# Two-layer transformer: stick-breaking attention, top-k sparse attention, convolutional gated MLPs

A Trainium2 kernel in raw Bass, and a series of changes to it. Each change is traced through the code, then its result is given.

The sync queue streams the weights in pieces of 1024 columns through the four-slot ring `raw`; the scalar engine rounds each piece into `w_hi`, the vector engine puts the remainder into `w_lo`, and the tensor engine multiplies both, ordered by `raw_full`, `hi_ready`, `lo_ready` and `piece_used`. The residual stays in `xres`, its scaled high and low halves in `xg`, and `stat`, `root` and `recip` produce the reciprocal root-mean-square `rs` for norms `m` = 0 to 3. Layer 0 attention walks eight head pairs in twelve slots each, layer 1 attention selects keys by a top-k search, and each layer ends with an MLP of eleven up-projection groups. Counting semaphores order every hand-over between engines. Pool stores the first twelve output tiles on `stored`, and the sync queue stores the last four on `tail_stored`.

## The inputs

The reference program's inputs, by name, type and shape:

~~~text
x: float32 [1, 256, 2048]
attn_norm_g: float32 [2, 2048]
ffn_norm_g: float32 [2, 2048]
sb_w_qkv: float32 [1, 2048, 6144]
sb_w_o: float32 [1, 2048, 2048]
dsa_w_in: float32 [1, 2048, 5264]
dsa_q_norm_g: float32 [1, 128]
dsa_k_norm_g: float32 [1, 128]
dsa_ik_norm_g: float32 [1, 128]
dsa_w_o: float32 [1, 2048, 2048]
ffn_w_up: float32 [2, 2048, 11264]
ffn_conv_w: float32 [2, 3, 11264]
ffn_conv_b: float32 [2, 11264]
ffn_w_down: float32 [2, 5632, 2048]
~~~

## The kernel

This version passes the check below. Parts that the changes do not touch are left out, as marked.

~~~python
from contextlib import ExitStack
import numpy as np
import concourse.bass as bass
from concourse import mybir
F32 = mybir.dt.float32
F32R = mybir.dt.float32r
ALU = mybir.AluOpType
ACT = mybir.ActivationFunctionType
AX = mybir.AxisListType
P = 128
D = 2048
T = 256
KT = D // P
FF = 5632
FT = FF // P
NH = 16
PAIRS = NH // 2
KVH = 4
TOPK = min(256, T // 4)
TI = TOPK
TOPK_STEPS = 2 * (2 + 2 * (TOPK // 8) - 1 + 8)
EPS = 1e-6
ATT_SCALE = float(P) ** -0.5
WI_SCALE = float(P) ** -0.5 * float(NH) ** -0.5
BIG = 1e30
PIECE = 1024
RING = 4
QKV0 = PAIRS * 12
WO = 4 * 8
UPG = FF // 512
UP = UPG * 16
DN = 4 * (FT // 2)
# ... lines 33 to 39 left out
BASE_WO = (QKV0, L1_Q + 4 * PAIRS)
NPIECES = BASE_WO[1] + WO + UP + DN
GROUPS = 4 + 2 * UPG + 4
V_GAIN = 0
V_CONV = 4 * KT
V_DSA = V_CONV + 2 * UPG * 32
NV = V_DSA + 3
C_TRI, C_ONE, C_AVG, C_ID, C_SBM, C_CM, C_COS, C_SIN = 0, 128, 256, 384, 512, 640, 1024, 1280
NC = 1536
ZN = 2 * (T + P)
Z1 = 2 * T
def build(nc, x_in, w_all, vecs_in, consts_in, out):
    with ExitStack() as ctx:
        def sb(name, shape, dt=F32, to=ctx):
            return to.enter_context(nc.sbuf_tensor(name, shape, dt))
        def sem(name):
            return ctx.enter_context(nc.semaphore(name))
        psum = ctx.enter_context(nc.psum_tensor("psum", [P, 8, 512], F32))
        raw = sb("raw", [P, RING, PIECE])
        w_hi = sb("w_hi", [P, RING, PIECE], F32R)
        w_lo = sb("w_lo", [P, RING, PIECE], F32R)
        xres = sb("xres", [P, KT, T])
        xg = sb("xg", [P, KT, 2 * T], F32R)
        vecs = sb("vecs", [P, 1104])
        avg_d = sb("avg_d", [P, P])
        rs = sb("rs", [P, 272])
        part = sb("part", [P, 4, T])
        upad = sb("upad", [P, 4, 264])
        conv = sb("conv", [P, 4, T])
        gates = sb("gates", [P, 4, T])
        with ExitStack() as mlp:
            hid = sb("hid", [P, FT, 2 * T], F32R, mlp)
        att_ctx = ctx.enter_context(ExitStack())
        att = sb("att", [P, NH, 2 * T], F32R, att_ctx)
        cst = sb("cst", [P, NC], F32, att_ctx)
        idr = sb("idr", [P, P], F32R, att_ctx)
        with ExitStack() as l0:
            sbm_r = sb("sbm_r", [P, P], F32R, l0)
            rsq = sb("rsq", [P, T], F32, l0)
# ... lines 79 to 119 left out
        rope_s = sb("rope_s", [P, 3, T], F32, l1)
        wi_t = sb("wi_t", [P, T], F32, l1)
        wi_s = sb("wi_s", [P, 2, NH], F32, l1)
        rcs = sb("rcs", [P, 2], F32, l1)
        raw_full = [sem(f"raw_full{s}") for s in range(RING)]
        hi_ready, lo_ready, piece_used = sem("hi_ready"), sem("lo_ready"), sem("piece_used")
        gains_in, vecs_in_s, avg_in, cst_in = sem("gains_loaded"), sem("vecs_loaded"), sem("avg_loaded"), sem("cst_loaded")
        x_loaded = [sem(f"x_loaded{g}") for g in range(4)]
        stored, pads_zero, ones_set, warm_set = sem("stored"), sem("pads_zero"), sem("ones_set"), sem("warm_set")
        xg_tile, col_done, tail_sum, tail_ready, tail_stored = sem("xg_tile"), sem("col_done"), sem("tail_sum"), sem("tail_ready"), sem("tail_stored")
        acc_free, b_copied = sem("acc_free"), sem("b_copied")
        x_ready, sq_ready, sqsum_ready, fold_ready = sem("x_ready"), sem("sq_ready"), sem("sqsum_ready"), sem("fold_ready")
        xhi_ready, xg_ready = sem("xhi_ready"), sem("xg_ready")
        stat_ready, root_ready, rs_ready = sem("stat_ready"), sem("root_ready"), sem("rs_ready")
        rsq_ready, id_ready = sem("rsq_ready"), sem("id_ready")
        ub_copied, up_scaled, tap0, tap1, tap2 = sem("ub_copied"), sem("up_scaled"), sem("tap0"), sem("tap1"), sem("tap2")
        silu_ready, gated, h_hi, h_ready = sem("silu_ready"), sem("gated"), sem("h_hi"), sem("h_ready")
        up_sum = sem("up_sum")
        qb_copied, kb_copied, q_sum, k_sum = sem("qb_copied"), sem("kb_copied"), sem("q_sum"), sem("k_sum")
# ... lines 139 to 160 left out
        THREE = ((0, 0), (0, 1), (1, 0))
        at, width = (0, 128), (128, 256)
        early_sq = gates[:, :, :], conv[:, :, :], part[:, :, :], upad[:, :, 2:T + 2]
        def f32(ap):
            return ap.bitcast(F32)
        def gain(m, tile):
            return vecs[:, bass.ds(V_GAIN + m * KT + tile, 1)]
        def times(i, n):
            return 0 if i is None else i * n
        block = ctx.enter_context(nc.Block())
        @block.sync
        def _(sp_q):
            for n in range(RING):
                sp_q.dma_start(raw[:, n, :], wg[:, n, :]).then_inc(raw_full[n], 16)
                sp_q.dma_start(xres[:, 4 * n:4 * n + 4, :], x_in[:, 4 * n:4 * n + 4, :]).then_inc(x_loaded[n], 16)
            sp_q.dma_start(avg_d[:, :], consts_in[:, NC:NC + P]).then_inc(avg_in, 16)
            loops = (NPIECES - RING) // RING
            with sp_q.Fori(0, loops) as i:
                for s in range(RING):
                    sp_q.wait_ge(lo_ready, i * RING + s + 1)
                    sp_q.dma_start(raw[:, s, :], wg[:, bass.ds(i * RING + RING + s, 1), :]).then_inc(raw_full[s], 16)
            for n in range(RING * (loops + 1), NPIECES):
                sp_q.wait_ge(lo_ready, n - RING + 1)
                sp_q.dma_start(raw[:, n % RING, :], wg[:, n, :]).then_inc(raw_full[n % RING], 16)
            for ct in range(4):
                sp_q.wait_ge(tail_ready, ct + 1)
                sp_q.dma_start(out[:, 12 + ct, :], xres[:, 12 + ct, :]).then_inc(tail_stored, 16)
            sp_q.wait_ge(tail_stored, 64)
        @block.gpsimd
        def _(pool):
            pool.memset(part[:, 0:2, :], 0.0).then_inc(warm_set, 1)
            pool.memset(upad[:, :, 0:2], 0.0).then_inc(pads_zero, 1)
            for g in range(3):
                pool.wait_ge(x_ready, 12 + g + 1)
                pool.dma_start(out[:, 4 * g:4 * g + 4, :], xres[:, 4 * g:4 * g + 4, :]).then_inc(stored, 16)
            pool.wait_ge(stored, 48)
        @block.scalar
        def _(act):
            def split(c, i=None, per=0):
                if c >= NPIECES:
                    return
                act.wait_ge(raw_full[c % RING], times(i, 16 * per // RING) + 16 * (c // RING + 1))
                if c >= RING or i is not None:
                    act.wait_ge(piece_used, times(i, per) + c - RING + 1)
                act.copy(w_hi[:, c % RING, :], raw[:, c % RING, :]).then_inc(hi_ready, 1)
            def norm(m, g):
                if m == 0:
                    split(g)
                    act.wait_ge(x_loaded[g], 16)
                else:
                    act.wait_ge(x_ready, 4 * (m - 1) + g + 1)
                for k in range(4):
                    act.activation(xg[:, 4 * g + k, 0:T], xres[:, 4 * g + k, :], ACT.Copy, scale=gain(m, 4 * g + k)).then_inc(xhi_ready, 1)
                if m:
                    if g > 1:
                        act.wait_ge(sqsum_ready, 3 * m + g - 1)
                    act.activation(conv[:, :, :] if g else gates[:, :, :], xres[:, 4 * g:4 * g + 4, :], ACT.Square).then_inc(sq_ready, 1)
            def root(m, bank):
                act.wait_ge(stat_ready, m + 1)
                act.activation(rs[:, 0:T + 2], psum[:, bank, 0:T + 2], ACT.Sqrt, bias=eps_ap).then_inc(root_ready, 1)
            def copy_b(group, bank0, last_piece):
                act.wait_ge(piece_used, last_piece + 1)
                if group:
                    act.wait_ge(x_ready, group)
                act.copy(part[:, :, :], psum[:, bank0:bank0 + 4, T:2 * T]).then_inc(b_copied, 1)
            def out_groups(base, per, m, e0=0, tail=None, head=None):
                for g in range(4):
                    for e in range(e0 if g == 0 else 0, per):
                        if head and g == 0:
                            head(e)
                        split(base + g * per + e + RING)
                        if tail and g == 0:
                            tail(e)
                        if g and e == 0 and m < 4:
                            norm(m, g - 1)
                    if m < 4 or g < 3:
                        copy_b(4 * (m - 1) + g, 4 * (g % 2), base + g * per + per - 1)
            eps_ap = vecs[:, NV:NV + 1]
            act.dma_start(vecs[:, 0:V_CONV], vecs_in[:, 0:V_CONV]).then_inc(gains_in, 16)
            act.preload_act_table_set("natural_log_exp_and_others")
            for g in range(4):
# ... lines 242 to 244 left out
            def l0_ab(j):
                act.wait_ge(la_ready, j + 1)
                if not isinstance(j, int) or j > 0:
                    act.wait_ge(a_ready, j)
                act.activation(aw[:, :], z_all, ACT.Exp).then_inc(aw_exp, 1)
                act.wait_ge(aw_exp, j + 1)
                if not isinstance(j, int) or j > 0:
                    act.wait_ge(o_ready, j)
                act.copy(aw_hl[:, 0, :], aw[:, :]).then_inc(aw_hi, 1)
            def l0_out(j):
                act.wait_ge(o_ready, j + 1)
                act.copy(att[:, bass.ds(2 * j, 2), 0:T], psum[:, 7, :].rearrange("p (h t) -> p h t", h=2)).then_inc(att_hi, 1)
            def l0_pair(j, i, per, first):
                for e in range(12):
                    split((0 if i is not None else 12 * j) + e + RING, i, per)
                    n0 = 12 * j
                    if e == 1 and not first:
                        l0_ab(j - 1)
                    if e == 0 and first:
                        act.dma_start(cst[:, :], consts_in[:, 0:NC]).then_inc(cst_in, 16)
                        act.dma_start(vecs[:, V_CONV:NV + 1], vecs_in[:, V_CONV:]).then_inc(vecs_in_s, 16)
                    if e < 2 and first:
                        for g in (2 * e, 2 * e + 1):
                            act.activation(early_sq[g], xres[:, 4 * g:4 * g + 4, :], ACT.Square).then_inc(sq_ready, 1)
                    if e == 4 and first:
                        act.wait_ge(cst_in, 16)
                        act.copy(idr[:, :], ident)
                        act.copy(tri_r[:, :], tri)
                        act.copy(neg_r[:, :], neg_one)
                        act.copy(sbm_r[:, :], cst[:, C_SBM:C_SBM + P]).then_inc(id_ready, 1)
                    if e == 6 and first:
                        act.wait_ge(vecs_in_s, 16)
                        root(0, 7)
                        act.preload_act_table_set("natural_log_exp_and_others")
# ... lines 279 to 285 left out
                    if e == 7:
                        act.wait_ge(piece_used, n0 + 8)
                        if not first:
                            act.wait_ge(k_ready, j)
                        act.copy(tk[:, :, :], psum[:, 2:4, T:2 * T]).then_inc(kb_copied, 1)
                    for at_e, scaled, src, dst, done in ((7 if first else 4, q_scaled, q0, q_hl, q_hi), (8, k_scaled, k0, k_hl, k_hi)):
                        if e == at_e:
                            act.wait_ge(scaled, j + 1)
                            if not first:
                                act.wait_ge(z_ready, j)
                            act.copy(dst[:, :, 0, :], src[:, :, :]).then_inc(done, 1)
                    if e == 10:
                        act.wait_ge(z_ready, j + 1)
                        if not first:
                            act.wait_ge(sp_sum, j)
                        act.activation(az[:, :], z_all, ACT.Abs).then_inc(az_ready, 1)
                        act.wait_ge(az_ready, j + 1)
                        act.activation(az[:, :], az[:, :], ACT.Exp, scale=-1.0).then_inc(e_ready, 1)
                        act.wait_ge(e_ready, j + 1)
                        act.activation(az[:, :], az[:, :], ACT.Ln, bias=1.0).then_inc(l_ready, 1)
                    if e == 11:
                        act.wait_ge(sp_sum, j + 1)
                        if not first:
                            act.wait_ge(la_ready, j)
                        act.copy(sp_hl[:, 0, :], sp[:, :]).then_inc(sp_hi, 1)
                        act.wait_ge(piece_used, n0 + 12)
                        if not first:
                            act.wait_ge(o_ready, j)
                        act.wait_ge(rs_ready, 1)
                        for st in range(2):
                            last = act.activation(v_hl[:, st, 0, :], psum[:, 4, st * T:(st + 1) * T], ACT.Copy, scale=rs[:, T + st:T + st + 1])
# ... lines 317 to 320 left out
            def l0_tail(e):
                if e == 1:
                    l0_ab(PAIRS - 1)
                if e == 3:
                    l0_out(PAIRS - 1)
            out_groups(BASE_WO[0], 8, 1, 0, l0_tail)
            def conv_scalars(layer, i, val, k, j):
                return vecs[:, bass.ds(V_CONV + layer * UPG * 32 + times(i, 32) + val * 16 + k * 4 + j, 1)]
            def up_slot(layer, i, e, base):
# ... lines 330 to 341 left out
                if e == 10:
                    act.wait_ge(tap2, u + 1)
                    act.activation(gates[:, :, :], conv[:, :, :], ACT.Silu).then_inc(silu_ready, 1)
                if e == 19:
                    act.wait_ge(gated, f + 1)
                    act.copy(hid[:, bass.ds(4 * i, 4), 0:T], gates[:, :, :]).then_inc(h_hi, 1)
            def mlp_layer(layer):
                base = BASE_WO[layer] + WO
                m = 1 + 2 * layer
                for e in range(7):
                    split(base + e + RING)
                    if e == 0:
                        norm(m, 3)
                    if e == 4:
                        root(m, 4)
                        act.preload_act_table_set("silu_and_others")
                with act.Fori(0, UPG) as i:
                    for e in range(7, 23):
                        split(base + e + RING, i, 16)
                        up_slot(layer, i, e, base)
                out_groups(base + UP, FT // 2, 2 + 2 * layer, 7)
            mlp_layer(0)
            act.dma_start(cst[:, :], consts_in[:, 0:NC]).then_inc(cst_in, 16)
            def evac_index(B, bank0, last_piece):
                act.wait_ge(piece_used, last_piece + 1)
                if not (isinstance(B, int) and B == 0):
                    act.wait_ge(qr_ready, B)
                n = T - TI
                act.copy(tu[:, :, TI:T], psum[:, bank0:bank0 + 2, n:2 * n]).then_inc(rb_copied, 1)
            def evac(B, bank0, nh, last_piece, nb):
                act.wait_ge(piece_used, last_piece + 1)
                act.wait_ge(qr_ready, B)
                act.copy(tu[:, 0:nh, :], psum[:, bank0:bank0 + nh, T:2 * T]).then_inc(rb_copied, 1)
                if nb is not None:
                    act.wait_ge(rb_u, nb + 1)
                    act.activation(usq[:, 0:nh, :], tu[:, 0:nh, :], ACT.Square).then_inc(rb_sq, 1)
            def norm_scale(nh, nb):
                act.wait_ge(ms_ready, nb + 1)
                act.activation(rsn[:, 0:nh, :], psum[:, 5, 0:nh * T].rearrange("p (h t) -> p h t", h=nh), ACT.Ln, bias=eps_ap).then_inc(ln_ready, 1)
                act.wait_ge(ln_ready, nb + 1)
                act.activation(rsn[:, 0:nh, :], rsn[:, 0:nh, :], ACT.Exp, scale=-0.5).then_inc(rsn_ready, 1)
            def relu(t):
                act.wait_ge(lg_ready, t + 1)
                act.wait_ge(sc_ready, t + 1)
                act.activation(rl[:, :, :], psum[:, 6:8, 0:384], ACT.Relu).then_inc(rl_ready, 1)
# ... lines 387 to 394 left out
            def prt_copy(t):
                act.wait_ge(tr_ready, t + 1)
                act.copy(prt[:, :, :], psum[:, 6:8, 0:384]).then_inc(pt_ready, 1)
            def out_hi(t):
                act.wait_ge(av_ready, t + 1)
                act.copy(att[:, bass.ds(2 * t, 2), 0:T], psum[:, 4, :].rearrange("p (h t) -> p h t", h=2)).then_inc(att_hi, 1)
            def set_v(g):
                act.copy(v_cur[:, :, :], v_all[:, :, bass.ds(g * P, P)]).then_inc(vcur_ready, 1)
# ... lines 403 to 457 left out
            def l1_head(e):
                if e == 0:
                    set_v(3)
                    exps(6)
                if e == 3:
                    exps(7)
# ... lines 464 to 476 left out
        def _(dve):
            def split(c, i=None, per=0):
                if c >= NPIECES:
                    return
                dve.wait_ge(hi_ready, times(i, per) + c + 1)
                dve.tensor_tensor(w_lo[:, c % RING, :], raw[:, c % RING, :], f32(w_hi[:, c % RING, :]), ALU.subtract).then_inc(lo_ready, 1)
            def fold(m):
                dve.wait_ge(sqsum_ready, 3 * m + 3)
                dve.tensor_tensor(gates[:, 0:2, :], gates[:, 0:2, :], gates[:, 2:4, :], ALU.add).then_inc(fold_ready, 1)
                dve.wait_ge(fold_ready, 2 * m + 1)
                dve.tensor_tensor(gates[:, 0, :], gates[:, 0, :], gates[:, 1, :], ALU.add).then_inc(fold_ready, 1)
            def norm(m, g):
                n = 4 * m + g
                if m == 0:
                    split(g)
                for k in range(4):
# ... lines 493 to 495 left out
                    if n == 0:
                        last.then_inc(xg_tile, 1)
                if n:
                    last.then_inc(xg_ready, 1)
                if m and g:
                    dve.wait_ge(sq_ready, n + 1)
                    if g > 1:
                        dve.wait_ge(sqsum_ready, 3 * m + g - 1)
                    dve.tensor_tensor(gates[:, :, :], gates[:, :, :], conv[:, :, :], ALU.add).then_inc(sqsum_ready, 1)
                if m and g == 3:
                    fold(m)
            def early_sums(g):
                dve.wait_ge(sq_ready, g + 1)
                if g > 1:
                    dve.wait_ge(sqsum_ready, g - 1)
                dve.tensor_tensor(gates[:, :, :], gates[:, :, :], early_sq[g], ALU.add).then_inc(sqsum_ready, 1)
            def recip(m):
                dve.wait_ge(root_ready, m + 1)
                dve.reciprocal(rs[:, 0:T + 2], rs[:, 0:T + 2]).then_inc(rs_ready, 1)
            def add_group(o, g, bank0):
                dve.wait_ge(b_copied, o + 1)
                dve.tensor_tensor(part[:, :, :], psum[:, bank0:bank0 + 4, 0:T], part[:, :, :], ALU.add).then_inc(acc_free, 1)
                dve.wait_ge(acc_free, GROUPS * (o // 8) + (4 + 2 * UPG) * (o // 4 % 2) + g + 1)
                dve.tensor_tensor(xres[:, 4 * g:4 * g + 4, :], xres[:, 4 * g:4 * g + 4, :], part[:, :, :], ALU.add).then_inc(x_ready, 1)
            def out_groups(base, per, m, e0=0, tail=None, head=None):
                for g in range(4):
                    for e in range(e0 if g == 0 else 0, per):
                        if head and g == 0:
                            head(e)
                        split(base + g * per + e + RING)
                        if tail and g == 0:
                            tail(e)
                        if g and e == 1 and m < 4:
                            norm(m, g - 1)
                    if m < 4 or g < 3:
                        add_group(4 * (m - 1) + g, g, 4 * (g % 2))
            def add_last():
                for ct in range(4):
                    dve.wait_ge(col_done, ct + 1)
                    dve.tensor_tensor(part[:, ct, :], psum[:, 4 + ct, 0:T], xres[:, 12 + ct, :], ALU.add).then_inc(tail_sum, 1)
                    dve.wait_ge(tail_sum, ct + 1)
                    dve.tensor_tensor(xres[:, 12 + ct, :], psum[:, 4 + ct, T:2 * T], part[:, ct, :], ALU.add).then_inc(tail_ready, 1)
            dve.wait_ge(gains_in, 16)
            for g in range(4):
                norm(0, g)
            def l0_out(j):
                dve.wait_ge(att_hi, j + 1)
                dst = att[:, bass.ds(2 * j, 2), :]
                dve.tensor_tensor(dst[:, :, T:2 * T], psum[:, 7, :].rearrange("p (h t) -> p h t", h=2), f32(dst[:, :, 0:T]),
                                  ALU.subtract).then_inc(att_ready, 1)
            def l0_aw_lo(j):
                dve.wait_ge(aw_hi, j + 1)
                dve.tensor_tensor(aw_hl[:, 1, :], aw[:, :], f32(aw_hl[:, 0, :]), ALU.subtract).then_inc(a_ready, 1)
            def over_heads(ap, n=2):
                return ap.unsqueeze(1).to_broadcast([P, n, T])
            def l0_pair(j, i, per, first):
                n0 = None if i is not None else 12 * j
                for e in range(12):
# ... lines 554 to 559 left out
                    if e == 6 and first:
                        recip(0)
                        dve.wait_ge(rs_ready, 1)
                        dve.tensor_scalar(rsq[:, :], rs[:, 0:T], ATT_SCALE, None, ALU.mult).then_inc(rsq_ready, 1)
                        dve.wait_ge(rsq_ready, 1)
                    if e == 1 and not first:
# ... lines 566 to 568 left out
                    for at_e, b_done, tmp, summed, scale, dst, done, bank in (
                            (3, qb_copied, tq, q_sum, rsq[:, :], q0, q_scaled, 0), (7, kb_copied, tk, k_sum, rs[:, 0:T], k0, k_scaled, 2)):
                        if e == at_e:
                            dve.wait_ge(b_done, j + 1)
                            dve.tensor_tensor(tmp[:, :, :], psum[:, bank:bank + 2, 0:T], tmp[:, :, :], ALU.add).then_inc(summed, 1)
                        if e == (6 if first and at_e == 3 else at_e):
                            dve.wait_ge(summed, j + 1)
                            dve.tensor_tensor(dst[:, :, :], tmp[:, :, :], over_heads(scale), ALU.mult).then_inc(done, 1)
                    for at_e, hi, src, dst, done in ((7 if first else 5, q_hi, q0, q_hl, q_ready), (8, k_hi, k0, k_hl, k_ready)):
                        if e == at_e:
                            dve.wait_ge(hi, j + 1)
                            dve.tensor_tensor(dst[:, :, 1, :], src[:, :, :], f32(dst[:, :, 0, :]), ALU.subtract).then_inc(done, 1)
                    if e == 11:
                        dve.wait_ge(l_ready, j + 1)
                        dve.scalar_tensor_tensor(out=sp[:, :], in0=z_all, scalar=0.0, in1=az[:, :],
                                                 op0=ALU.max, op1=ALU.add).then_inc(sp_sum, 1)
                    if e == 11:
                        dve.wait_ge(sp_hi, j + 1)
                        dve.tensor_tensor(sp_hl[:, 1, :], sp[:, :], f32(sp_hl[:, 0, :]), ALU.subtract).then_inc(sp_ready, 1)
                        dve.wait_ge(v_hi, j + 1)
                        for st in range(2):
                            last = dve.scalar_tensor_tensor(out=v_hl[:, st, 1, :], in0=psum[:, 4, st * T:(st + 1) * T], scalar=rs[:, T + st:T + st + 1],
                                                            in1=f32(v_hl[:, st, 0, :]), op0=ALU.mult, op1=ALU.subtract)
                        last.then_inc(v_ready, 1)
# ... lines 593 to 595 left out
            def l0_tail(e):
                if e == 1:
                    l0_aw_lo(PAIRS - 1)
                if e == 3:
                    l0_out(PAIRS - 1)
            out_groups(BASE_WO[0], 8, 1, 0, l0_tail)
            def conv_scalars(layer, i, val, k, j):
                return vecs[:, bass.ds(V_CONV + layer * UPG * 32 + times(i, 32) + val * 16 + k * 4 + j, 1)]
            def up_slot(layer, i, e):
# ... lines 605 to 607 left out
                if e in (7, 15):
                    dve.wait_ge(ub_copied, u + 1)
                    dve.tensor_tensor(part[:, :, :], psum[:, 4 * val:4 * val + 4, 0:T], part[:, :, :], ALU.add).then_inc(acc_free, 1)
                    dve.wait_ge(acc_free, GROUPS * layer + 4 + 2 * i + val + 1)
                    dve.tensor_tensor(upad[:, :, 2:T + 2], part[:, :, :], over_heads(rs[:, 0:T], 4), ALU.mult).then_inc(up_scaled, 1)
                if e in (9, 17):
                    dve.wait_ge(tap0, u + 1)
# ... lines 615 to 620 left out
                if e == 18:
                    dve.wait_ge(silu_ready, f + 1)
                    dve.tensor_tensor(gates[:, :, :], gates[:, :, :], conv[:, :, :], ALU.mult).then_inc(gated, 1)
                if e == 20:
                    dve.wait_ge(h_hi, f + 1)
                    dst = hid[:, bass.ds(4 * i, 4), :]
                    dve.tensor_tensor(dst[:, :, T:2 * T], gates[:, :, :], f32(dst[:, :, 0:T]), ALU.subtract).then_inc(h_ready, 1)
            def mlp_layer(layer):
                base = BASE_WO[layer] + WO
                m = 1 + 2 * layer
                if layer == 0:
                    dve.wait_ge(pads_zero, 1)
                    dve.wait_ge(vecs_in_s, 16)
                for e in range(7):
                    if e == 1:
                        norm(m, 3)
                    split(base + e + RING)
                    if e == 4:
                        recip(m)
                        dve.wait_ge(rs_ready, m + 1)
                with dve.Fori(0, UPG) as i:
                    for e in range(7, 23):
                        split(base + e + RING, i, 16)
                        up_slot(layer, i, e)
                out_groups(base + UP, FT // 2, 2 + 2 * layer, 7)
            mlp_layer(0)
            def evac_index(B, bank0):
                n = T - TI
                dve.wait_ge(rb_copied, B + 1)
                dve.tensor_tensor(tu[:, :, TI:T], psum[:, bank0:bank0 + 2, 0:n], tu[:, :, TI:T], ALU.add).then_inc(rb_sum, 1)
            def evac(B, bank0, nh, nb):
                dve.wait_ge(rb_copied, B + 1)
                dve.tensor_tensor(tu[:, 0:nh, :], psum[:, bank0:bank0 + nh, 0:T], tu[:, 0:nh, :], ALU.add).then_inc(rb_sum, 1)
                dve.wait_ge(rb_sum, B + 1)
                dve.tensor_tensor(tu[:, 0:nh, :], tu[:, 0:nh, :], over_heads(rs[:, 0:T], nh), ALU.mult).then_inc(rb_u, 1)
            def rope_index(B, after):
                n = T - TI
# ... lines 658 to 694 left out
            def add_scores(t):
                dve.wait_ge(rl_ready, t + 1)
                for h in range(2):
                    dve.wait_ge(sc_half if h else sc_ready, t + 1)
                    for th in range(2):
                        c = slice(at[th], at[th] + width[th])
                        last = dve.scalar_tensor_tensor(out=score[:, c], in0=rl[:, h, c], scalar=wi_s[:, th, bass.ds(2 * t + h, 1)],
                                                        in1=score[:, c], op0=ALU.mult, op1=ALU.add)
                    last.then_inc(sc_ready if h else sc_half, 1)
            step = [0]
            def both(op):
                for th in (1, 0):
                    if step[0] >= 2:
                        dve.wait_ge(topk_s, step[0] - 1)
                    op(th, slice(at[th], at[th] + width[th])).then_inc(topk_s, 1)
                    step[0] += 1
            def mask_scores():
                dve.wait_ge(sc_ready, PAIRS + 1)
                both(lambda th, c: dve.tensor_tensor(score[:, c], score[:, c], cmask[:, c], ALU.add))
                both(lambda th, c: dve.tensor_copy(work[:, c], score[:, c]))
            def top_rounds(lo, hi):
                for r in range(lo, hi):
                    both(lambda th, c: dve.max(top8[:, th, :], work[:, c]))
                    if r < TOPK // 8 - 1:
                        both(lambda th, c: dve.match_replace(work[:, c], top8[:, th, :], work[:, c], -3e38))
# ... lines 720 to 740 left out
            def normalise(t):
                dve.wait_ge(p_ready, t + 1)
                dve.reciprocal(rc[:, :, :], sums[:, :, :]).then_inc(rc_ready, 1)
                dve.wait_ge(rc_ready, t + 1)
                for h in range(2):
# ... lines 746 to 749 left out
            def out_lo(t):
                dve.wait_ge(att_hi, PAIRS + t + 1)
                dst = att[:, bass.ds(2 * t, 2), :]
                dve.tensor_tensor(dst[:, :, T:2 * T], psum[:, 4, :].rearrange("p (h t) -> p h t", h=2), f32(dst[:, :, 0:T]),
                                  ALU.subtract).then_inc(att_ready, 1)
# ... lines 755 to 779 left out
            for e in range(4):
                split(L1_KI + e + RING)
                if e == 0:
                    recip(2)
                    dve.wait_ge(rs_ready, 3)
                    dve.tensor_scalar(rcs[:, :], rs[:, T:T + 2], WI_SCALE, None, ALU.mult).then_inc(rcs_s, 1)
                    rope_prev(0, "qi")
                if e == 1:
# ... lines 788 to 823 left out
            def topk_a(e):
                if e == 0:
                    top_rounds(6, 8)
            def topk_b(e):
                if e == 0:
                    select(0)
            def topk_c(e):
                if e == 0:
                    select(1)
# ... lines 833 to 839 left out
            def l1_head(e):
                if e in (0, 3):
                    maxes(6 + e // 3)
                    normalise(6 + e // 3)
# ... lines 844 to 854 left out
        def _(pe):
            def mm(o, lhsT, rhs, start=False):
                return pe.matmul(o, lhsT, rhs, start=start, stop=True, skip_group_check=True)
            def proj(c, i, per, bank0, act_in, kts, k0_, cols, first, by_tile=False, by_col=False):
                pe.wait_ge(lo_ready, times(i, per) + c + 1)
                s = c % RING
                for ct in range(cols // P):
                    for kk in range(kts):
                        w = slice(kk * cols + ct * P, kk * cols + (ct + 1) * P)
                        k = k0_ + kk
                        if by_tile and ct == 0:
                            pe.wait_ge(xg_tile, kk + 1)
                        mm(psum[:, bank0 + ct, :], w_hi[:, s, w], act_in[:, k, :], first and kk == 0)
                        last = mm(psum[:, bank0 + ct, 0:T], w_lo[:, s, w], act_in[:, k, 0:T])
                    if by_col:
                        last.then_inc(col_done, 1)
                if not by_col:
                    last.then_inc(piece_used, 1)
# ... lines 873 to 884 left out
            def proj_tokens(c, i, per, places, kts, k0_, cols, first):
                pe.wait_ge(lo_ready, times(i, per) + c + 1)
                s = c % RING
                for kk in range(kts):
                    w = slice(kk * cols, (kk + 1) * cols)
                    for th in range(2):
                        k = k0_ + kk
                        new = first and kk == 0 and places[th][1]
                        x_hi, x_lo = xg[:, k, th * P:(th + 1) * P], xg[:, k, T + th * P:T + (th + 1) * P]
                        mm(places[th][0], x_hi, w_hi[:, s, w], new)
                        mm(places[th][0], x_hi, w_lo[:, s, w])
                        last = mm(places[th][0], x_lo, w_hi[:, s, w])
                last.then_inc(piece_used, 1)
            def stat(m, bank):
                pe.wait_ge(fold_ready, 2 * (m + 1))
                if m == 0:
                    pe.wait_ge(avg_in, 16)
                mm(psum[:, bank, 0:T], avg_d[:, :], gates[:, 0, :], True)
                for th in range(2):
                    last = mm(psum[:, bank, T + th:T + th + 1], gates[:, 0, th * P:(th + 1) * P], avg_d[:, 0:1])
                last.then_inc(stat_ready, 1)
            def settle(bank):
                for n in range(3):
                    mm(psum[:, bank, 0:P], xg[:, 0, 0:P], xg[:, 1, 0:P], True)
            def out_groups(base, layer, per, src, n0, ready, tail=None):
                for g in range(4):
                    n = GROUPS * layer + n0 + g
                    if g >= 2 or n0:
                        pe.wait_ge(acc_free, n - 1)
                    for e in range(per):
                        if g == 0:
                            ready(e)
                        final = layer and n0 and g == 3 and e == per - 1
                        proj(base + g * per + e, None, 0, 4 * (g % 2), src, 2, 2 * e, 512, e == 0, by_col=final)
                        if tail and g == 0:
                            tail(e)
            def l0_logits(j):
                pe.wait_ge(q_ready, j + 1)
                pe.wait_ge(k_ready, j + 1)
                if not (isinstance(j, int) and j == 0):
                    pe.wait_ge(a_ready, j)
                for h in range(2):
                    for n, (kp, qp) in enumerate(THREE):
                        new = h == 0 and n == 0
                        mm(psum[:, 5, h * T:(h + 1) * T], k_hl[:, h, kp, 0:P], q_hl[:, h, qp, :], new)
                        mm(psum[:, 6, h * P:(h + 1) * P], k_hl[:, h, kp, P:T], q_hl[:, h, qp, P:T], new)
                mask = sbm_r[:, :].unsqueeze(1).to_broadcast([P, 2, P])
                mm(psum[:, 5, :].rearrange("p (h t) -> p h t", h=2)[:, :, 0:P], idr[:, :], mask)
                mm(psum[:, 6, 0:T].rearrange("p (h t) -> p h t", h=2), idr[:, :], mask).then_inc(z_ready, 1)
            def l0_tri(j):
                pe.wait_ge(sp_ready, j + 1)
                late = psum[:, 5, :].rearrange("p (h t) -> p h t", h=2)[:, :, P:T]
                for part_ in range(2):
                    mm(psum[:, 5, :], tri_r[:, :], sp_hl[:, part_, 0:Z1])
                    mm(late, neg_r[:, :], sp_hl[:, part_, Z1:ZN].rearrange("p (h t) -> p h t", h=2))
                    for h in range(2):
                        last = mm(psum[:, 6, h * P:(h + 1) * P], tri_r[:, :], sp_hl[:, part_, Z1 + h * P:Z1 + (h + 1) * P])
                last.then_inc(la_ready, 1)
            def l0_av(j):
                pe.wait_ge(a_ready, j + 1)
                pe.wait_ge(v_ready, j + 1)
                if not (isinstance(j, int) and j == 0):
                    pe.wait_ge(att_ready, j)
                for h in range(2):
                    for n, (vp, ap) in enumerate(THREE):
                        mm(psum[:, 7, h * T:(h + 1) * T], v_hl[:, 0, vp, h * P:(h + 1) * P], aw_hl[:, ap, h * T:(h + 1) * T], h == 0 and n == 0)
                        last = mm(psum[:, 7, h * T + P:(h + 1) * T], v_hl[:, 1, vp, h * P:(h + 1) * P],
                                  aw_hl[:, ap, Z1 + h * P:Z1 + (h + 1) * P])
                last.then_inc(o_ready, 1)
            def l0_pair(j, i, per, first):
                c0 = 0 if i is not None else 12 * j
                for e in range(12):
# ... lines 957 to 961 left out
                    if kind < 2:
                        proj(c0 + e, i, per, 2 * kind, xg, 4, 4 * q, 256, q == 0, by_tile=first and e == 0)
                    else:
                        proj_tokens(c0 + e, i, per, ((psum[:, 4, 0:T], True), (psum[:, 4, T:2 * T], False)), 4, 4 * q, 256, q == 0)
                    if e == 1 and not first:
                        l0_tri(j - 1)
                    if e == 6 and first:
                        stat(0, 7)
                    if e == 3 and not first:
                        l0_av(j - 1)
                    if e == 10:
                        if first:
                            pe.wait_ge(id_ready, 1)
                        l0_logits(j)
            pe.wait_ge(warm_set, 1)
            for n in range(7):
                mm(psum[:, 7, 0:T], part[:, 0, 0:P], part[:, 1, :], True)
            l0_pair(0, None, 0, True)
            with pe.Fori(1, PAIRS) as i:
                l0_pair(i, i, 12, False)
            def l0_tail(e):
                if e == 1:
                    l0_tri(PAIRS - 1)
                if e == 3:
                    l0_av(PAIRS - 1)
                    settle(4)
            def wo0_ready(e):
                if e == 0:
                    pe.wait_ge(k_ready, PAIRS)
                pe.wait_ge(att_ready, e + 1)
            out_groups(BASE_WO[0], 0, 8, att, 0, wo0_ready, l0_tail)
            def up_body(layer, i, fi, base, m):
                for e in range(16):
                    if e % 8 == 0:
                        pe.wait_ge(acc_free, GROUPS * layer + 3 + 2 * i + e // 8)
                    if m is not None and e < 8 and e % 2 == 0:
                        pe.wait_ge(xg_ready, 4 * m + e // 2)
                    if m is not None and e == 8:
                        pe.wait_ge(root_ready, m + 1)
                    proj(base + e, fi, 16, 4 * (e // 8), xg, 2, 2 * (e % 8), 512, e % 8 == 0)
                    if m is not None and e == 4:
                        pe.wait_ge(acc_free, GROUPS * layer + 4)
                        stat(m, 4)
                        settle(5)
            def mlp_layer(layer):
                base = BASE_WO[layer] + WO
                up_body(layer, 0, None, base, 1 + 2 * layer)
                with pe.Fori(1, UPG) as i:
                    up_body(layer, i, i, base, None)
                out_groups(base + UP, layer, FT // 2, hid, 4 + 2 * UPG,
                           lambda e: pe.wait_ge(h_ready, UPG * layer + e // 2 + 1))
            mlp_layer(0)
            def mean_squares(nh, nb):
                pe.wait_ge(rb_sq, nb + 1)
                if not (isinstance(nb, int) and nb == 0):
                    pe.wait_ge(rsn_ready, nb)
                mm(psum[:, 5, 0:nh * T], avg_h, usq[:, 0:nh, :], True).then_inc(ms_ready, 1)
            def turn_wi():
                pe.wait_ge(wi_sum, 1)
                for th in range(2):
                    last = pe.transpose(psum[:, 4, th * P:(th + 1) * P], wi_t[:, th * P:(th + 1) * P], ident)
                last.then_inc(wi_turned, 1)
# ... lines 1024 to 1046 left out
            def transposes(t):
                pe.wait_ge(pn_ready, t + 1)
                for h in range(2):
                    for o, c in ((0, 0), (1, 1), (2, 2)):
                        last = pe.transpose(psum[:, 6 + h, o * P:(o + 1) * P], pr[:, h, c * P:(c + 1) * P], ident)
                last.then_inc(tr_ready, 1)
            def values(t, n_v):
# ... lines 1054 to 1057 left out
                mm(o, v_cur[:, 0, :], prt[:, :, 0:T], True)
                mm(o[:, :, P:T], v_cur[:, 1, :], prt[:, :, T:384]).then_inc(av_ready, 1)
            def block1(B, i, per, par, prev_nh, prev_nb, t_log, t_score, g_score, t_tr, n_v, base):
                if isinstance(B, int) and B == 9:
# ... lines 1062 to 1123 left out
            def wo1_ready(e):
                if e == 0:
                    pe.wait_ge(rb_sum, 19)
                pe.wait_ge(att_ready, PAIRS + e + 1)
            out_groups(BASE_WO[1], 1, 8, att, 0, wo1_ready, l1_tail)
            mlp_layer(1)
def _pieces(w, kts, cols):
    k, n = w.shape
    return w.reshape(k // (P * kts), kts, P, n // cols, cols).transpose(3, 0, 2, 1, 4).reshape(n // cols, k // (P * kts), P, PIECE)
# ... lines 1133 to 1149 left out
def kernel(x, attn_norm_g, ffn_norm_g, sb_w_qkv, sb_w_o, dsa_w_in, dsa_q_norm_g, dsa_k_norm_g, dsa_ik_norm_g, dsa_w_o,
# ... lines 1151 to 1161 left out
    def mlp(layer):
        up = a["up"][layer]
        both = np.concatenate([_pieces(up[:, :FF], 2, 512), _pieces(up[:, FF:], 2, 512)], axis=1)
        return flat(both, _pieces(a["dn"][layer], 2, 512))
# ... lines 1166 to 1185 left out
    aps = {n: nc.dram_tensor(n, v.shape, F32, kind="ExternalInput").ap() for n, v in ins.items()}
    out = nc.dram_tensor("out_t", (P, KT, T), F32, kind="ExternalOutput").ap()
# ... lines 1188 to 1192 left out
~~~

## The check

Each version is built for the chip and then run in the instruction-level simulator with its race detector on. The run must end, and the outputs must be finite and agree with the reference within bounds. A version can fail by a data race (a PSUM bank conflict among them), a semaphore race, a deadlock, NaN or inf, wrong values, a read of memory that it has not written, or a refusal by the build. The simulator fills memory that was never written with NaN and refuses most reads of bytes that still belong to an earlier tile.

## Change 1, to the kernel above

~~~diff
--- before.py
+++ after.py
@@ -60,11 +60,11 @@
         w_lo = sb("w_lo", [P, RING, PIECE], F32R)
         xres = sb("xres", [P, KT, T])
         xg = sb("xg", [P, KT, 2 * T], F32R)
-        vecs = sb("vecs", [P, 1104])
+        vecs = sb("vecs", [P, NV + 1])
         avg_d = sb("avg_d", [P, P])
-        rs = sb("rs", [P, 272])
+        rs = sb("rs", [P, T + 2])
         part = sb("part", [P, 4, T])
-        upad = sb("upad", [P, 4, 264])
+        upad = sb("upad", [P, 4, T + 2])
         conv = sb("conv", [P, 4, T])
         gates = sb("gates", [P, 4, T])
         with ExitStack() as mlp:
@@ -217,7 +217,7 @@
                     act.activation(conv[:, :, :] if g else gates[:, :, :], xres[:, 4 * g:4 * g + 4, :], ACT.Square).then_inc(sq_ready, 1)
             def root(m, bank):
                 act.wait_ge(stat_ready, m + 1)
-                act.activation(rs[:, 0:T + 2], psum[:, bank, 0:T + 2], ACT.Sqrt, bias=eps_ap).then_inc(root_ready, 1)
+                act.activation(rs[:, :], psum[:, bank, 0:T + 2], ACT.Sqrt, bias=eps_ap).then_inc(root_ready, 1)
             def copy_b(group, bank0, last_piece):
                 act.wait_ge(piece_used, last_piece + 1)
                 if group:
@@ -262,7 +262,7 @@
                         l0_ab(j - 1)
                     if e == 0 and first:
                         act.dma_start(cst[:, :], consts_in[:, 0:NC]).then_inc(cst_in, 16)
-                        act.dma_start(vecs[:, V_CONV:NV + 1], vecs_in[:, V_CONV:]).then_inc(vecs_in_s, 16)
+                        act.dma_start(vecs[:, V_CONV:], vecs_in[:, V_CONV:]).then_inc(vecs_in_s, 16)
                     if e < 2 and first:
                         for g in (2 * e, 2 * e + 1):
                             act.activation(early_sq[g], xres[:, 4 * g:4 * g + 4, :], ACT.Square).then_inc(sq_ready, 1)
@@ -294,7 +294,7 @@
                             if not first:
                                 act.wait_ge(z_ready, j)
                             act.copy(dst[:, :, 0, :], src[:, :, :]).then_inc(done, 1)
-                    if e == 10:
+                    if e == 9:
                         act.wait_ge(z_ready, j + 1)
                         if not first:
                             act.wait_ge(sp_sum, j)
@@ -511,7 +511,7 @@
                 dve.tensor_tensor(gates[:, :, :], gates[:, :, :], early_sq[g], ALU.add).then_inc(sqsum_ready, 1)
             def recip(m):
                 dve.wait_ge(root_ready, m + 1)
-                dve.reciprocal(rs[:, 0:T + 2], rs[:, 0:T + 2]).then_inc(rs_ready, 1)
+                dve.reciprocal(rs[:, :], rs[:, :]).then_inc(rs_ready, 1)
             def add_group(o, g, bank0):
                 dve.wait_ge(b_copied, o + 1)
                 dve.tensor_tensor(part[:, :, :], psum[:, bank0:bank0 + 4, 0:T], part[:, :, :], ALU.add).then_inc(acc_free, 1)
@@ -578,7 +578,7 @@
                         if e == at_e:
                             dve.wait_ge(hi, j + 1)
                             dve.tensor_tensor(dst[:, :, 1, :], src[:, :, :], f32(dst[:, :, 0, :]), ALU.subtract).then_inc(done, 1)
-                    if e == 11:
+                    if e == 10:
                         dve.wait_ge(l_ready, j + 1)
                         dve.scalar_tensor_tensor(out=sp[:, :], in0=z_all, scalar=0.0, in1=az[:, :],
                                                  op0=ALU.max, op1=ALU.add).then_inc(sp_sum, 1)
@@ -903,9 +903,6 @@
                 for th in range(2):
                     last = mm(psum[:, bank, T + th:T + th + 1], gates[:, 0, th * P:(th + 1) * P], avg_d[:, 0:1])
                 last.then_inc(stat_ready, 1)
-            def settle(bank):
-                for n in range(3):
-                    mm(psum[:, bank, 0:P], xg[:, 0, 0:P], xg[:, 1, 0:P], True)
             def out_groups(base, layer, per, src, n0, ready, tail=None):
                 for g in range(4):
                     n = GROUPS * layer + n0 + g
@@ -937,8 +934,7 @@
                 for part_ in range(2):
                     mm(psum[:, 5, :], tri_r[:, :], sp_hl[:, part_, 0:Z1])
                     mm(late, neg_r[:, :], sp_hl[:, part_, Z1:ZN].rearrange("p (h t) -> p h t", h=2))
-                    for h in range(2):
-                        last = mm(psum[:, 6, h * P:(h + 1) * P], tri_r[:, :], sp_hl[:, part_, Z1 + h * P:Z1 + (h + 1) * P])
+                    last = mm(psum[:, 6, 0:T], tri_r[:, :], sp_hl[:, part_, Z1:ZN])
                 last.then_inc(la_ready, 1)
             def l0_av(j):
                 pe.wait_ge(a_ready, j + 1)
@@ -969,7 +965,7 @@
                         stat(0, 7)
                     if e == 3 and not first:
                         l0_av(j - 1)
-                    if e == 10:
+                    if e == 9:
                         if first:
                             pe.wait_ge(id_ready, 1)
                         l0_logits(j)
@@ -984,7 +980,6 @@
                     l0_tri(PAIRS - 1)
                 if e == 3:
                     l0_av(PAIRS - 1)
-                    settle(4)
             def wo0_ready(e):
                 if e == 0:
                     pe.wait_ge(k_ready, PAIRS)
@@ -1002,7 +997,6 @@
                     if m is not None and e == 4:
                         pe.wait_ge(acc_free, GROUPS * layer + 4)
                         stat(m, 4)
-                        settle(5)
             def mlp_layer(layer):
                 base = BASE_WO[layer] + WO
                 up_body(layer, 0, None, base, 1 + 2 * layer)
~~~

The change trims `vecs`, `rs` and `upad`, removes `settle`, merges two matmuls of `l0_tri` into one, and runs the logits and softplus steps of `l0_pair` one slot earlier. Two things are to be checked: whether every access stays within the trimmed buffers, and whether the waits on `z_ready`, `l_ready` and `sp_sum` can all be met in the new order and still cover each reuse.

`V_CONV` is 64 and `UPG` is 11, so `V_DSA` is 768, `NV` is 771 and `vecs` keeps 772 columns. The largest gain index is 63, the largest `conv_scalars` index is 64 + 352 + 320 + 31 = 767, and `eps_ap` is column 771. `vecs[:, V_CONV:]` names the same 708 columns as before. The printed uses of `rs` and `upad` end at `T + 2` = 258, so they fit.

In slot 9 the scalar `split` needs its loaded piece, on `raw_full`, and that slot's projection, which stands before `l0_logits(j)` on the tensor queue. `q_ready` and `k_ready` come from slots up to 8. The scalar engine then raises `l_ready` in slot 9, the vector engine `sp_sum` in slot 10, and slot 11 consumes it: no wait points forward. `act.wait_ge(sp_sum, j)` still guards `az`, `pe.wait_ge(a_ready, j)` guards banks 5 and 6, and the previous pair's `sp_hi` wait guards `sp` against the scalar engine's copy.

The merged matmul reads `Z1:ZN`, 768 - 512 = 256 columns, the two former halves. `settle` carried no semaphore, and banks 4 and 5 are next written by starting matmuls.

Verdict: it passes the check.

Result: the version passed the check.

## Change 2, on top of change 1

~~~diff
--- before.py
+++ after.py
@@ -217,7 +217,8 @@
                     act.activation(conv[:, :, :] if g else gates[:, :, :], xres[:, 4 * g:4 * g + 4, :], ACT.Square).then_inc(sq_ready, 1)
             def root(m, bank):
                 act.wait_ge(stat_ready, m + 1)
-                act.activation(rs[:, :], psum[:, bank, 0:T + 2], ACT.Sqrt, bias=eps_ap).then_inc(root_ready, 1)
+                n = T + 2 if m % 2 == 0 else T
+                act.activation(rs[:, 0:n], psum[:, bank, 0:n], ACT.Sqrt, bias=eps_ap).then_inc(root_ready, 1)
             def copy_b(group, bank0, last_piece):
                 act.wait_ge(piece_used, last_piece + 1)
                 if group:
@@ -510,8 +511,9 @@
                     dve.wait_ge(sqsum_ready, g - 1)
                 dve.tensor_tensor(gates[:, :, :], gates[:, :, :], early_sq[g], ALU.add).then_inc(sqsum_ready, 1)
             def recip(m):
+                n = T + 2 if m % 2 == 0 else T
                 dve.wait_ge(root_ready, m + 1)
-                dve.reciprocal(rs[:, :], rs[:, :]).then_inc(rs_ready, 1)
+                dve.reciprocal(rs[:, 0:n], rs[:, 0:n]).then_inc(rs_ready, 1)
             def add_group(o, g, bank0):
                 dve.wait_ge(b_copied, o + 1)
                 dve.tensor_tensor(part[:, :, :], psum[:, bank0:bank0 + 4, 0:T], part[:, :, :], ALU.add).then_inc(acc_free, 1)
@@ -899,9 +901,10 @@
                 pe.wait_ge(fold_ready, 2 * (m + 1))
                 if m == 0:
                     pe.wait_ge(avg_in, 16)
-                mm(psum[:, bank, 0:T], avg_d[:, :], gates[:, 0, :], True)
-                for th in range(2):
-                    last = mm(psum[:, bank, T + th:T + th + 1], gates[:, 0, th * P:(th + 1) * P], avg_d[:, 0:1])
+                last = mm(psum[:, bank, 0:T], avg_d[:, :], gates[:, 0, :], True)
+                if m % 2 == 0:
+                    for th in range(2):
+                        last = mm(psum[:, bank, T + th:T + th + 1], gates[:, 0, th * P:(th + 1) * P], avg_d[:, 0:1])
                 last.then_inc(stat_ready, 1)
             def out_groups(base, layer, per, src, n0, ready, tail=None):
                 for g in range(4):
~~~

The change limits `stat`, `root` and `recip` to the first `T` columns when `m` is odd, omitting the two per-token column matmuls there. Two things are to be checked: whether every reader of `rs[:, T:T + 2]` takes its values from an even `m`, and whether `stat_ready` still rises once per call, after all the `psum` columns that `root` reads are written.

`mlp_layer` uses `m = 1 + 2 * layer`, that is 1 and 3; the attention norms use 0 and 2. The printed readers of the two extra columns are the value scaling of layer 0, with `rs[:, T + st:T + st + 1]` behind `act.wait_ge(rs_ready, 1)`, and `rcs`, which takes `rs[:, T:T + 2]` behind `dve.wait_ge(rs_ready, 3)`. These belong to `m` = 0 and `m` = 2, where `n` is still 258. The MLP multiplies by `over_heads(rs[:, 0:T], 4)`, inside 256 columns, so it never needs what an odd `m` now leaves alone.

For odd `m`, `last` is the single matmul into `psum[:, bank, 0:T]`; for even `m` it is the second column matmul. Either way one `last.then_inc(stat_ready, 1)` ends the call, so the count after norm `m` is `m + 1`, the value `root` waits for. The Trainium skill's page "TensorE: Matmul & The Clock Gate" states that matmuls complete in program order, so this increment covers the earlier ones. `root` reads `0:n` and `recip` inverts the same `n` columns, so each column read was written for that `m`.

Verdict: it passes the check.

Result: the version passed the check.

## Change 3, on top of change 2

~~~diff
--- before.py
+++ after.py
@@ -184,8 +184,8 @@
                 sp_q.dma_start(raw[:, n % RING, :], wg[:, n, :]).then_inc(raw_full[n % RING], 16)
             for ct in range(4):
                 sp_q.wait_ge(tail_ready, ct + 1)
-                sp_q.dma_start(out[:, 12 + ct, :], xres[:, 12 + ct, :]).then_inc(tail_stored, 16)
-            sp_q.wait_ge(tail_stored, 64)
+                sp_q.dma_start(out[:, 12 + ct, :], xres[:, 12 + ct, :]).then_inc(stored, 16)
+            sp_q.wait_ge(stored, 112)
         @block.gpsimd
         def _(pool):
             pool.memset(part[:, 0:2, :], 0.0).then_inc(warm_set, 1)
~~~

The change makes the last four output stores on the SP queue increment `stored` in place of `tail_stored`, and the SP queue's final wait becomes `stored` at 112. Two things are to be checked: whether `stored` may be incremented by DMAs from both the SP and Pool queues, and whether the Pool queue's `pool.wait_ge(stored, 48)` is met only once its own three stores have landed.

The Pool queue issues three stores with `.then_inc(stored, 16)`, behind `x_ready` 13, 14 and 15. The SP queue now issues four more with the same increment, behind `tail_ready` 1 to 4. The total is 7 * 16 = 112, so `sp_q.wait_ge(stored, 112)` needs every store. The SP increments themselves wait on `tail_ready`, which `add_last` raises from `col_done`; that chain contains no wait on `stored`.

`pool.wait_ge(stored, 48)` counts three stores without saying which. Pool's third store may still be in flight when `tail_ready` reaches 1 and SP's first store lands. Then 16 + 16 from Pool and 16 from SP make 48. The Trainium skill's page "DMA: Bandwidth & Descriptors" states that DMAs in flight on one semaphore can fill each other's counts. Nothing orders SP's increment after Pool's wait, so either set can meet it: a semaphore race on `stored`.

On a chip no output would be lost, since nothing follows Pool's wait in its block and SP still waits for all seven stores; only the simulator's rule is broken.

Verdict: it fails with a semaphore race.

Result: the version failed with a semaphore race.

~~~text
SemaphoreRace: SP (I-109) increments semaphore 115:stored from 48 to 64 and is not ordered after Pool (I-11091)'s wait for it >= 48, which can be met by Pool (I-122) (incremented it to 16), Pool (I-124) (incremented it to 32), Pool (I-126) (incremented it to 48) and also by Pool (I-124) (incremented it to 32), Pool (I-126) (incremented it to 48) and this update: on hardware the wait may pass after either.
~~~
